# A change to a kernel

A Trainium2 kernel in raw Bass for eight cores. Each change is traced through the code before it is run; then its result is given, and at the end why.

## The inputs

From the reference program:

~~~python
D_MODEL = 2048
BATCH = 16
SEQ = 2048
DEPTH = 2
WIDTH_POOL = D_MODEL // 4
WIDTH_CONV = (3 * D_MODEL) // 8
WIDTH_SGU = D_MODEL - WIDTH_POOL - WIDTH_CONV
POOL_WINDOWS = (2, 4, 8, 16)
N_POOL_GROUPS = len(POOL_WINDOWS)
POOL_GROUP_DIM = WIDTH_POOL // N_POOL_GROUPS
CONV_WIDTH = 31
N_SGU_HEADS = 6
SGU_HEAD_DIM = WIDTH_SGU // N_SGU_HEADS
CHUNK = 128
D_FF = 4 * D_MODEL
IN_WIDTH = WIDTH_POOL + 2 * WIDTH_CONV + 2 * WIDTH_SGU
N_MOD = 6
LN_EPS = 1e-5
ALPHA = (2.0 * DEPTH) ** 0.25
BETA = (8.0 * DEPTH) ** -0.25
MOD_INIT = 0.5
kernel_name = 'hybrid_pool_conv_sgu_deepnorm_block'
def setup_inputs(seed: int = 0) -> dict:
    key = jax.random.key(seed)
    ks = jax.random.split(key, 24)
    f32 = jnp.float32
    nrm = lambda k, shape, s: jax.random.normal(k, shape, f32) * s
    L, D = DEPTH, D_MODEL
    return {
        'x': nrm(ks[0], (BATCH, SEQ, D), 1.0),
        'c': nrm(ks[1], (BATCH, D), 1.0),
        'w_mod': nrm(ks[2], (L, D, N_MOD * D), MOD_INIT * D ** -0.5),
        'b_mod': nrm(ks[3], (L, N_MOD * D), 0.02),
        'w_in': nrm(ks[4], (L, D, IN_WIDTH), D ** -0.5),
        'w_pool': nrm(ks[5], (L, N_POOL_GROUPS, POOL_GROUP_DIM, POOL_GROUP_DIM), POOL_GROUP_DIM ** -0.5),
        'ls_pool': 1.0 + nrm(ks[6], (L, WIDTH_POOL), 0.02),
        'conv_w': nrm(ks[7], (L, CONV_WIDTH, WIDTH_CONV), CONV_WIDTH ** -0.5),
        'conv_b': nrm(ks[8], (L, WIDTH_CONV), 0.02),
        'ln_conv_g': 1.0 + nrm(ks[9], (L, WIDTH_CONV), 0.02),
        'ln_conv_b': nrm(ks[10], (L, WIDTH_CONV), 0.02),
        'w_sgu': nrm(ks[11], (L, N_SGU_HEADS, CHUNK, CHUNK), CHUNK ** -0.5),
        'b_sgu': 1.0 + nrm(ks[12], (L, N_SGU_HEADS, CHUNK), 0.02),
        'ln_sgu_g': 1.0 + nrm(ks[13], (L, WIDTH_SGU), 0.02),
        'ln_sgu_b': nrm(ks[14], (L, WIDTH_SGU), 0.02),
        'w_out': nrm(ks[15], (L, D, D), BETA * D ** -0.5),
        'ln_mix_g': 1.0 + nrm(ks[16], (L, D), 0.02),
        'ln_mix_b': nrm(ks[17], (L, D), 0.02),
        'w_ff1': nrm(ks[18], (L, D, D_FF), D ** -0.5),
        'w_ff2': nrm(ks[19], (L, D_FF, D), BETA * D_FF ** -0.5),
        'ln_ff_g': 1.0 + nrm(ks[20], (L, D), 0.02),
        'ln_ff_b': nrm(ks[21], (L, D), 0.02),
    }
~~~

## The kernel

This version passes the check below. Parts that the changes do not touch are left out, as marked.

~~~python
import numpy as np
import concourse.bass as bass
import concourse.mybir as mybir
from concourse.bass_utils import run_bass_kernel_spmd
from contextlib import ExitStack
F32 = mybir.dt.float32
BF16 = mybir.dt.bfloat16
U8 = mybir.dt.uint8
I32 = mybir.dt.int32
AF = mybir.ActivationFunctionType
ALU = mybir.AluOpType
D = 2048
KC = 16
T = 512
L_ALL = 2
SEQ = 2048
UE = 4096
ZE = 4096
CE = 2560
KE = 2048
NCV = 12
PIECE = 2048
NPIECE = 8
ALPHA = (2.0 * L_ALL) ** 0.25
EPS = 1e-5
EPSM = EPS / (ALPHA * ALPHA)
NCORES = 8
NGC = 192
NMU = NGC // 2
U_A, U_GV, U_ZU, U_OUT, U_F1, U_F2 = 0, 2, 8, 11, 19, 51
NU = 83
NSU = 56
NPASS = 4
NHX = 4
COL = {1: 0, 2: 1, 5: 2, 6: 3, 7: 4, 3: 5, 4: 6}
PPN = (("lncg", 6), ("lncb", 6), ("lnsg", 6), ("lnsb", 6), ("ls", 4),
       ("lnmg", 16), ("lnmb", 16), ("lnfg", 16), ("lnfb", 16), ("cb", 48))
NPP = L_ALL * sum(n for _, n in PPN)
HALO = 4
HW = 64 + HALO
SHM, S1M, GMA, SHF, S1F, GFA = range(6)
NBANK = 6
SUMB, SQB = 6, 7
class Sem:
    def __init__(self, h):
        self.h, self.n = h, 0
class Events:
    def __init__(self, old):
        self.old, self.new = old, {}
    def up(self, sem, by, *names):
        sem.n += by
        for name in names:
            assert name not in self.new, name
            self.new[name] = (sem.h, sem.n)
        return sem.h, by
    def at(self, name):
        if self.old is None:
            return None
        return self.old[name]
class Engine:
    def __init__(self, e, ev):
        self.e, self.ev, self.seen = e, ev, {}
    def wait_ge(self, name):
        got = self.ev.at(name)
        if got is not None and self.seen.get(got[0].name, 0) < got[1]:
            self.e.wait_ge(got[0], got[1])
            self.seen[got[0].name] = got[1]
class Plan:
    def __init__(self, npair):
        self.npair = npair
        self.raw = []
        self.units = []
        self.begin, self.end = {}, {}
        self.rr = 0
        self.uses = [0] * NBANK
        self.turns = {}
        self.f = 0
        self.ln = 0
        self.held = {}
    def bank(self):
        i = self.rr % NBANK
        self.rr += 1
        self.uses[i] += 1
        return i, self.uses[i]
    def turn(self, buf, *names):
        was = self.turns.get(buf, ())
        self.turns[buf] = names
        return was
    def unit(self, kind, g, store=False):
        i = len(self.units)
        self.units.append((kind, g, store))
        self.begin.setdefault(len(self.raw), []).append(i)
        return i
    def done(self, i, *names):
        self.end.setdefault(len(self.raw), []).append((i, names))
    def add(self, *step):
        self.raw.append(step)
    def steps(self):
        out, live, last = [], {}, {}
        freed, fetched, stored = {}, {}, set()
        self.place = {}
        issued = 0
        def fill():
            nonlocal issued
            while issued < len(self.units):
                kind, g, keep = self.units[issued]
                size = 1 if kind == "s" else 4
                busy = {p for i in live for p in self.place[i]}
                spots = [p for p in range(0, NPIECE, size) if not busy & set(range(p, p + size))]
                if not spots:
                    return
                lo = min(spots, key=lambda p: max(last.get(p + d, -1) for d in range(size)))
                cnt = fetched.get((kind, g), 0)
                fetched[(kind, g)] = cnt + 1
                how, store = "load", False
                if kind in ("m", "f"):
                    how = "cast"
                elif kind in ("w", "z"):
                    late = kind == "z" or g % NU < U_F1
                    how = "cast" if cnt <= late else "load"
                    store = how == "cast" and cnt == late
                if store:
                    stored.add(issued)
                self.place[issued] = tuple(range(lo, lo + size))
                was = sorted({w for p in self.place[issued] for w in freed.get(p, ())}, key=str)
                out.append(("unit", issued, kind, g, lo, how, store, was))
                for p in self.place[issued]:
                    last[p] = issued
                live[issued] = True
                issued += 1
        for n, step in enumerate(self.raw):
            for i in self.begin.get(n, ()):
                fill()
                assert issued > i, (i, issued, step)
            out.append(step)
            for i, names in self.end.get(n, ()):
                live.pop(i)
                for p in self.place[i]:
                    freed[p] = tuple(names) + ((("stored", i),) if i in stored else ())
                fill()
        assert issued == len(self.units)
        return out
class Bg:
    def __init__(self, items, s0, s1):
        self.items, self.s0, self.s1, self.done = items, s0, s1, 0
    def pump(self, i):
        want = len(self.items) * (i + 1 - self.s0) / float(self.s1 - self.s0)
        while self.done < len(self.items) and self.done < want:
            self.items[self.done]()
            self.done += 1
    def flush(self):
        while self.done < len(self.items):
            self.items[self.done]()
            self.done += 1
def make_plan(npair):
    P = Plan(npair)
    NP_ = L_ALL * npair
    def mod(u):
        i = P.unit("m", u)
        P.done(i, ("mod_pe", u))
        P.add("mod", u, i, P.bank())
    def stat(n, sub, b, oc, pos):
        si = pos % 2
        sqt = (si, P.turn(("sq", si), ("acq", n, sub, b, pos))) if pos > 0 else None
        prev = P.first.get(b)
        if pos == 0:
            P.first[b] = oc
        P.add("stat", n, sub, b, oc, pos, prev, sqt)
    P.first = {}
    def stats():
        i = P.ln
        P.ln += 1
        return i, P.turn("stat", ("ln_last", i)), P.turn(("t", 0), ("recip", i))
    def main_ln(n, sub, b, extra):
        idx = []
        def begin():
            idx.append(stats())
        items = [lambda: None, lambda: (begin(), P.add("sa", n, sub, b, idx[0])),
                 lambda: P.add("sb", idx[0], float(D), 1), lambda: None, lambda: P.add("sc", idx[0][0])]
        for kc in range(KC):
            items.append(lambda kc=kc: P.add("norm", n, sub, b, kc, idx[0][0]))
            if extra[kc] is not None:
                items.append(extra[kc])
        return items
    def ln_mix(n, b):
        return main_ln(n, 0, b, [lambda kc=kc: P.add("h", n, 1, b, kc) for kc in range(KC)])
    def ln_ff(n, b):
        extra = [None] * KC
        for q in range(4):
            extra[q * 4 + 3] = lambda q=q: P.add("park", n, b, q)
        return main_ln(n, 1, b, extra)
    def hstream(n):
        def ld(i):
            P.add("hld", n, i, P.turn(("hx", i % NHX), ("h", n, 0, i // KC, i % KC)))
        def use(i):
            P.add("huse", n, i)
            if i + NHX < 2 * KC:
                ld(i + NHX)
        return [lambda: [ld(i) for i in range(NHX)]] + [lambda i=i: use(i) for i in range(2 * KC)]
    def plain_ff(n):
        return n % npair == 0
    def pair(n):
        l, p = n // npair, n % npair
        first = p == 0
        plain = plain_ff(n)
        ticks, att, bgs = [], {}, []
        def at(t, fn):
            att.setdefault(t, []).append(fn)
        def held(key, kind, g, begin):
            if begin:
                P.held[key] = P.unit(kind, g)
            return P.held[key]
        def gate(b, c):
            i = held("in", "w", l * NU + U_GV + c, b == 0)
            P.add("gate", n, b, c, i, P.bank(), P.turn(("ft", b), ("val", n, b, c)))
        def val(b, c):
            i = P.held["in"]
            if b == 1:
                P.done(i, ("val_pe", n, 1, c))
            P.add("val", n, b, c, i, P.bank(), P.turn(("hp", b), ("hs", n, b, c)))
        def cload(u):
            P.add("cload", n, u, "cast" if p < 2 else "load", p == 1)
        def conv(u):
            P.add("conv", n, u, P.bank(), P.turn(("co", u % 2), ("cs", n, u)))
            for v in (u + 1,) if u < 3 else (4, 5) if u == 3 else (u + 2,):
                if v < NCV:
                    cload(v)
        def csq(b, c):
            P.add("csq", n, b, c, P.turn(("hp", c % 2), ("cstat", n, b, c)))
        cln = {}
        def cstats(b, c):
            if c == 0:
                cln[b] = stats()
            P.add("cstat", n, b, c, cln[b])
        def conv_ln(b):
            def two(c):
                for k in (c, c + 1):
                    P.add("cnorm", n, b, k, cln[b][0], P.turn(("at", k % 2), ("silu", n, b, k)))
                for k in (c, c + 1):
                    P.add("silu", n, b, k)
            return [lambda: P.add("sb", cln[b], 768.0, 0), lambda: None, lambda: P.add("sc", cln[b][0])] + [
                lambda c=c: two(c) for c in range(0, 6, 2)]
        def pool(b, g):
            i = held("in", "w", l * NU + U_A + g // 2, g % 2 == 0 and b == 0)
            if g % 2 == 1 and b == 1:
                P.done(i, ("a_pe", n, b, g))
            P.add("a", n, b, g, i, P.bank(), P.turn(("at", b), ("pooled", n, b, g), ("ahalo", n, b, g)),
                  P.turn(("ft", 0), ("pooled", n, b, g)), P.turn(("ft", 1), ("pooled", n, b, g)))
        def zv(b, tb, i3):
            i = held("z", "z", l * 3 + i3, b == 0 and tb == 0)
            if b == 1 and tb == 3:
                P.done(i, ("zv_pe", n, b, tb, i3))
            P.add("zv", n, b, tb, i3, i, P.bank())
        def zu(b, h):
            i = held("in", "w", l * NU + U_ZU + h // 2, h % 2 == 0 and b == 0)
            if h % 2 == 1 and b == 1:
                P.done(i, ("zu_pe", n, b, h))
            P.add("zu", n, b, h, i, P.bank())
        def out(b, oc, begin, end):
            i = held("out", "w", l * NU + U_OUT + oc // 2, begin)
            if end:
                P.done(i, ("out_pe", n, b, oc))
            bank = P.bank()
            P.add("out", n, b, oc, i, bank)
            P.add("resid", n, 0, b, oc, bank, 0, True)
            stat(n, 0, b, oc, oc)
        def ff1(b, q, i, half, unit, names):
            j = half * 8 + i
            f = P.f % 2
            P.f += 1
            if names:
                P.done(unit, ("ff1_pe", n, q, b, j), *names[1:])
            P.add("ff1", n, q, b, j, half, unit, P.bank(), f, P.turn(("ft", f), ("f", n, q, b, j)))
        def ff2(b, q, i, half, unit, names):
            oc = half * 8 + i
            if names:
                P.done(unit, ("ff2_pe", n, q, b, oc), *names[1:])
            bank = P.bank()
            P.add("ff2", n, q, b, oc, half, unit, bank)
            P.add("resid", n, 1, b, oc, bank, q, q == NPASS - 1)
            if q == NPASS - 1:
                stat(n, 1, b, oc, 2 * i + half)
        def prep(su, unit):
            P.add("prep", l, su, unit, su % 2, P.turn(("st", su % 2), ("sstored", l, su)))
        def ff1_plain(q):
            def tick(i, b, half, begin, end):
                g = l * NU + U_F1 + q * 8 + i
                kind = "w" if q == 0 else "f"
                unit = held("ff", kind, g, begin)
                su = (q - 1) * 8 + i
                ff1(b, q, i, half, unit, end and ((0,) if q == 0 else (0, ("astored", l, su), ("prep", l, su))))
                if begin and q > 0:
                    prep(su, unit)
                if q == 0 and not plain and b == 1 and half == 1:
                    P.add("fcomb", n, q, i)
# ... lines 296 to 304 left out
        def ff2_plain(q):
            def tick(i, k):
                b, half = k % 2, k // 2
                g = l * NU + U_F2 + q * 8 + i
                su = 24 + q * 8 + i
                unit = held("ff", "f", g, k == 0)
                ff2(b, q, i, half, unit, (0, ("astored", l, su), ("prep", l, su)) if k == 3 else None)
                if k == 0:
                    prep(su, unit)
            for i in range(8):
                for k in range(4):
                    ticks.append(lambda i=i, k=k: tick(i, k))
        class Block:
            def __init__(self, typ, q, i):
                self.typ, self.q, self.i = typ, q, i
                self.su = (q - 1) * 8 + i if typ == 1 else 24 + q * 8 + i
                self.key = (n, typ, q, i)
# ... lines 322 to 353 left out
        def chain(blocks):
            order = []
            for k, blk in enumerate(blocks):
                order += [(blk, 2), (blk, 5)]
                if k:
                    order += [(blocks[k - 1], 7), (blocks[k - 1], 6)]
                order += [(blk, 1), (blk, 4), (blk, 3)]
            order += [(blocks[-1], 7), (blocks[-1], 6)]
            for blk, m in order:
                ticks.append(lambda blk=blk, m=m: blk.product(m))
# ... lines 364 to 370 left out
            at(4 * c + 10, lambda c=c: conv(2 * c + 1))
            for b in range(2):
                at(4 * c + 12, lambda b=b, c=c: P.add("ycload", n, b, c))
        at(4, lambda: cload(0))
        at(31, lambda: P.add("hgsave", n))
        for g in range(4):
            for b in range(2):
# ... lines 378 to 414 left out
        else:
# ... lines 416 to 418 left out
            bgs.append(Bg([lambda k=k: P.add("hcomb2", n, k) for k in range(8)], 132, 164))
            for q in range(NPASS):
                last = len(ticks)
                chain([Block(2, q, i) for i in range(8)]
                      + [Block(1, q + 1, i) for i in range(8) if q + 1 < NPASS])
        if n < NP_ - 1:
            bgs.append(Bg(hstream(n + 1), last + 1, len(ticks) - 2))
# ... lines 426 to 428 left out
        mods = lambda us: [lambda u=u: mod(u) for u in us]
# ... lines 430 to 432 left out
            bgs.append(Bg(mods(range(40, 48)), 108, 158))
        elif l == 0:
            a, z = 48 + 48 * (p - 1) // (npair - 1), 48 + 48 * p // (npair - 1)
            bgs.append(Bg(mods(range(a, z)), 4, 66))
        at(10, lambda: P.add("consts", l, n, P.bank(), P.bank()))
        P.add("constload", l, n)
        P.add("hghalo", n)
        for i, f in enumerate(ticks):
            f()
            for a in att.get(i, ()):
                a()
# ... lines 444 to 447 left out
            b_.flush()
        assert max(att) < len(ticks)
    P.nt = P.nr = 0
    P.add("setup")
    for b in range(2):
        for q in range(4):
            P.add("xload", 0, b, q)
# ... lines 455 to 466 left out
def build_program(npair):
    P = make_plan(npair)
    steps = P.steps()
    old = None
    for _ in range(2):
        nc, old = emit(npair, P, steps, old)
    return nc
def emit(npair, P, steps, old):
    nc = bass.Bass("TRN2", target_bir_lowering=False, dynamic_dma_scratch_size=4096)
    ntile = 2 * npair
    def dram(name, shape, dt, kind):
        return nc.dram_tensor(name, shape, dt, kind=kind).ap()
# ... lines 479 to 495 left out
    ev = Events(old)
    es = ExitStack()
    with es:
        def sem(name):
            return Sem(es.enter_context(nc.semaphore(name)))
        pe, act, dve, pool, sp = (Engine(e, ev) for e in (nc.tensor, nc.scalar, nc.vector, nc.gpsimd, nc.sync))
        pe_done, act_done, dve_done, pool_done = (sem(f"{x}_done") for x in ("pe", "act", "dve", "pool"))
        consts_in = [sem(f"consts_in{i}") for i in range(3)]
        unit_hw = [sem(f"unit_hw{i}") for i in range(NPIECE)]
        unit_sw = [sem(f"unit_sw{i}") for i in range(NPIECE)]
        stored = [sem(f"stored{i}") for i in range(NPIECE)]
        const_in = sem("const_in")
        conv_hw = [sem(f"conv_hw{i}") for i in range(2)]
        conv_sw = [sem(f"conv_sw{i}") for i in range(2)]
        conv_kept = [sem(f"conv_kept{i}") for i in range(2)]
        sum_out = [sem(f"sum_out{i}") for i in range(2)]
        a_out = [sem(f"a_out{i}") for i in range(2)]
        x_in = [sem(f"x_in{i}") for i in range(8)]
        hx_in = [sem(f"hx_in{i}") for i in range(NHX)]
        parked = [sem(f"parked{i}") for i in range(8)]
# ... lines 516 to 519 left out
        ARENA = 225088
        arena = es.enter_context(nc.sbuf_tensor("arena", [128, ARENA], U8))[:, :]
        psum = es.enter_context(nc.psum_tensor("ps", [128, 8 * 512], F32))[:, :]
        banks = [psum[:, i * 512:(i + 1) * 512] for i in range(8)]
        cur = [0]
        def alloc(nbytes):
            lo = (cur[0] + 63) // 64 * 64
            cur[0] = lo + nbytes
            assert cur[0] <= ARENA, cur[0]
            return lo
        def view(lo, dt, n):
            return arena[:, lo:lo + n * (4 if dt in (F32, I32) else 2)].bitcast(dt)
        XO = [alloc(32768) for _ in range(2)]
        HO = [alloc(16384) for _ in range(2)]
        HX0 = alloc(24576)
        F0 = alloc(57344)
# ... lines 536 to 538 left out
        YO = [alloc(16384) for _ in range(2)]
        HGO = [alloc(48 * HW * 2) for _ in range(2)]
        assert HGO[1] - HGO[0] == 48 * HW * 2
        VGO = [alloc(1024) for _ in range(2)]
        ATO = [alloc(528 * 4) for _ in range(2)]
        HPO = [alloc(1024) for _ in range(2)]
        COO = [alloc(1024) for _ in range(2)]
        assert cur[0] <= end_f
        cur[0] = end_f
        VLO = [HX0, HX0 + 6144]
        WKO = HX0 + 12288
        RG = alloc(NPIECE * PIECE)
        sq = [view(alloc(2048), F32, 512) for _ in range(2)]
        ACO = alloc(8192)
        acc = [view(ACO, F32, 512), view(ACO + 4096, F32, 512)]
        acq = [view(ACO + 2048, F32, 512), view(ACO + 6144, F32, 512)]
        rbuf = [view(ACO + 2048 * i, F32, 512) for i in range(4)]
        CVO = [ACO - 2048, ACO - 2048 + 5120]
        tb_ = [view(alloc(2048), F32, 512) for _ in range(2)]
        tmpa = tb_[0]
        ft = [view(alloc(528 * 4), F32, 528) for _ in range(2)]
# ... lines 560 to 583 left out
        fT = [view(F0 + b * 16384, BF16, KC * T).rearrange("p (k t) -> p k t", t=T) for b in range(2)]
        hX = [view(HX0 + m * 8192, BF16, 8 * T).rearrange("p (k t) -> p k t", t=T) for m in range(3)]
        fX = [view(FX0 + m * 8192, BF16, 8 * T).rearrange("p (k t) -> p k t", t=T) for m in range(3)]
        hx_in_buf = [view(HX0 + i * 2048, F32, T) for i in range(NHX)]
        cvw = [view(o, BF16, CE) for o in CVO]
        sums = [view(FX0 + i * 10240, BF16, 5120).rearrange("p (m t) -> p m t", t=1024) for i in range(2)]
        hg = view(HGO[0], BF16, 2 * 48 * HW).rearrange("p (b g t) -> p b g t", b=2, t=HW)
        vln = [view(o, BF16, 4 * 768).rearrange("p (b f) -> p b f", f=768) for o in VLO]
# ... lines 592 to 595 left out
        for nm, cnt in PPN:
            ppo[nm] = (o, cnt)
            o += L_ALL * cnt
        def ppv(nm, l, i0=0, cnt=1):
            o_, per = ppo[nm]
            return pp[:, o_ + l * per + i0:o_ + l * per + i0 + cnt]
        def dsc(m, l, kc, b):
            a = ((l * 6 + m) * 16 + kc) * 2 + b
            return der[:, a:a + 1]
        def mod_at(m, l, kc):
            return ("mod", l * 48 + m * 8 + kc // 2)
        def slot(i, dt, lo, cnt):
            return view(RG + P.place[i][0] * PIECE + lo, dt, cnt)
        def cbuf(u):
            return 0 if u < 4 else u % 2
        def ff1_last(n):
            return ("ff1_pe", n, NPASS - 1, 1, 15) if n % npair == 0 else ("prod", 6, n, 1, NPASS - 1, 7)
        def ff2_last(n):
            return ("ff2_pe", n, NPASS - 1, 1, 15) if n % npair == 0 else ("prod", 6, n, 2, NPASS - 1, 7)
        def operand(m, plain, extra, k):
            if m in (1, 6, 7):
                return extra[(1, 6, 7).index(m)][:, k, :]
            return plain[{2: 0, 5: 1, 4: 0, 3: 1}[m]][:, k + (8 if m in (5, 4) else 0), :]
        def cell(what, i):
            return {"11": (0, i), "12": (1, i), "21": (0, i + 8), "22": (1, i + 8)}[what]
        def vg(b, tb, i3):
            return view((YO[b] + 10240 + tb * 1024, HGO[b] + tb * 1024, VGO[b])[i3], F32, 256)
        def x_rows(n, b):
            return (b * npair + n % npair) * 128
        def pe_program():
            e = pe.e
            def take(bank):
                if bank[1] > 1:
                    pe.wait_ge(("free", bank[0], bank[1] - 1))
                return banks[bank[0]]
# ... lines 631 to 792 left out
        def act_program():
            e = act.e
            def h_op(n, sub, b, kc, src):
                l = n // npair
                msc, msh = ((S1M, SHM), (S1F, SHF))[sub]
                act.wait_ge(mod_at(msc, l, kc))
                act.wait_ge(mod_at(msh, l, kc))
                if sub == 1:
                    act.wait_ge(("zu_pe", n, b, 5))
                elif n > 0:
                    act.wait_ge(ff1_last(n - 1))
                names = [("h", n, sub, b, kc)]
                e.activation(out=hT[b][:, kc, :], in_=src, func=AF.Identity, scale=dsc(msc, l, kc, b),
                             bias=dsc(msh, l, kc, b)).then_inc(*ev.up(act_done, 1, *names))
            for s in steps:
# ... lines 808 to 900 left out
                elif k == "zfin":
                    _, n, b, tb = s
                    sm = small[b * 4 + tb]
                    act.wait_ge(("vshift", n, b, tb))
                    for i3 in range(3):
                        act.wait_ge(("zv", n, b, tb, i3))
                        names = [("zfin", n, b, tb)] if i3 == 2 else []
                        e.activation(out=vln[b][:, tb, i3 * 256:(i3 + 1) * 256], in_=vg(b, tb, i3), func=AF.Identity,
# ... lines 909 to 915 left out
                elif k == "stat":
                    _, n, sub, b, oc, pos, prev, sqt = s
                    act.wait_ge(("xf", n, sub, b, oc))
                    if pos == 0:
                        if n > 0 or sub > 0:
                            act.wait_ge(("sa", n, 0, b) if sub else ("sa", n - 1, 1, b))
                        e.activation(out=acq[b], in_=xT[b][:, oc, :], func=AF.Square).then_inc(
                            *ev.up(act_done, 1, ("sq", n, sub, b, 0)))
# ... lines 924 to 961 left out
        def dve_program():
            e = dve.e
            def ins(i, *names):
                i.then_inc(*ev.up(dve_done, 1, *names))
            for s in steps:
# ... lines 967 to 1103 left out
                elif k == "sgu":
# ... lines 1105 to 1117 left out
                    e.tensor_tensor(out=yT[b][:, 10 + h, :], in0=ft[b][:, 0:T], in1=yT[b][:, 10 + h, :],
                                    op=ALU.mult).then_inc(*ev.up(dve_done, 1, ("sgu", n, b, h)))
                elif k == "resid":
                    _, n, sub, b, oc, bank, q, final = s
# ... lines 1122 to 1135 left out
                        *ev.up(dve_done, 1, ("free", *bank), *names))
                elif k == "hcomb":
                    _, n, kk = s
                    for b in range(2):
                        dve.wait_ge(("h", n, 1, b, kk))
                        dve.wait_ge(("h", n, 1, b, kk + 8))
                    ins(e.tensor_tensor(out=hX[0][:, kk, :], in0=hT[0][:, kk, :], in1=hT[1][:, kk + 8, :], op=ALU.add))
# ... lines 1143 to 1239 left out
                elif k == "ff1":
# ... lines 1241 to 1243 left out
                    e.scalar_tensor_tensor(out=fT[b][:, j, :], in0=banks[bank[0]], scalar=0.0, in1=ft[f][:, 0:T],
                                           op0=ALU.is_gt, op1=ALU.mult).then_inc(
                        *ev.up(dve_done, 1, ("f", n, q, b, j), ("free", *bank)))
        def load(q, eng, s):
            _, i, kind, g, lo, how, store, was = s
            for w in was:
                q.wait_ge(w)
            if kind == "s":
                l, su, m = g
                rows = slice((l * NSU + su) * 128, (l * NSU + su + 1) * 128)
                q.wait_ge(("astored" if m in (3, 4) else "sstored", l, su))
                eng.dma_start(out=slot(i, BF16, 0, 1024),
                              in_=ws_d[rows, COL[m] * 1024:(COL[m] + 1) * 1024]).then_inc(
# ... lines 1257 to 1260 left out
            if how == "cast":
                eng.dma_start(out=slot(i, BF16, 0, UE), in_=f_d[rows, :], max_dma_last_dim=8192).then_inc(
                    *ev.up(unit_sw[lo], 16, ("unit", i)))
            else:
                q.wait_ge(("copy", kind, g))
                eng.dma_start(out=slot(i, BF16, 0, UE), in_=b_d[rows, :]).then_inc(
                    *ev.up(unit_hw[lo], 16, ("unit", i)))
        def conv_load(q, eng, n, u, how):
            l, i = n // npair, cbuf(u)
            if u in (0, 5) and n > 0:
                q.wait_ge(("sa", n - 1, 1, 0 if u == 0 else 1))
                q.wait_ge(("acq", n - 1, 1, 1, KC - 1))
            if u > 0 and u != 5:
                v = u - 1 if u < 5 else u - 2
                q.wait_ge(("conv_pe", n, v))
                if n % npair == 1:
                    q.wait_ge(("ckept", l, v))
            rows = slice((l * NCV + u) * 128, (l * NCV + u + 1) * 128)
            if how == "cast":
                eng.dma_start(out=cvw[i], in_=wcv_d[rows, :], max_dma_last_dim=8192).then_inc(
                    *ev.up(conv_sw[i], 16, ("cunit", n, u)))
            else:
                q.wait_ge(("ckept", l, u))
                eng.dma_start(out=cvw[i], in_=wcvb_d[rows, :]).then_inc(*ev.up(conv_hw[i], 16, ("cunit", n, u)))
        def pool_program():
            e = pool.e
            for s in steps:
# ... lines 1288 to 1295 left out
                elif k == "consts":
                    _, l, n, *two = s
                    w3 = wsm.rearrange("p (a t) -> p a t", t=128)
                    pool.wait_ge(("constload", n))
                    e.affine_select(out=w3, in_=w3, pattern=[[0, 6], [1, 128]], compare_op=ALU.is_ge, fill=0.0,
                                    base=0, channel_multiplier=-1).then_inc(*ev.up(pool_done, 1, ("wsm", n)))
                    pool.wait_ge(("wsm", n))
                    e.tensor_copy(out=wmt.rearrange("p a t -> p (a t)"), in_=wsm).then_inc(
                        *ev.up(pool_done, 1, ("wmt", n)))
                    e.tensor_copy(out=wpb.rearrange("p a t -> p (a t)"), in_=wpf).then_inc(
                        *ev.up(pool_done, 1, ("wpb", n)))
                elif k == "hghalo":
                    _, n = s
                    if n > 0:
                        pool.wait_ge(ff2_last(n - 1))
                        if (n - 1) % npair == 0:
                            pool.wait_ge(("sstored", (n - 1) // npair, NSU - 1))
                            pool.wait_ge(("sstored", (n - 1) // npair, NSU - 2))
                        if n % npair:
                            pool.wait_ge(("hgsave", n - 1))
                    for b in range(2):
                        if n % npair == 0:
# ... lines 1318 to 1321 left out
                elif k == "hgsave":
                    _, n = s
                    pool.wait_ge(("hghalo", n, 1))
                    for b in range(2):
                        for c in range(6):
                            pool.wait_ge(("hgload", n, b, c))
                        names = [("hgsave", n)] if b == 1 else []
                        e.tensor_copy(out=hhalo[:, b], in_=hg[:, b, :, HW - HALO:HW]).then_inc(
                            *ev.up(pool_done, 1, *names))
                elif k == "a":
                    _, n, b, g, i, bank, was, _, _ = s
                    for w in was:
                        pool.wait_ge(w)
                    if n % npair == 0:
                        m = e.memset(aT[b][:, 0:16], 0.0)
                    else:
                        pool.wait_ge(("ahalo", n - 1, b, g))
                        m = e.tensor_copy(out=aT[b][:, 0:16], in_=ahalo[:, b, g])
                    m.then_inc(*ev.up(pool_done, 1, ("athalo", n, b, g)))
# ... lines 1341 to 1367 left out
        def sp_program():
            e = sp.e
            for s in steps:
# ... lines 1371 to 1375 left out
                elif k == "unit":
# ... lines 1377 to 1379 left out
                    elif store:
                        b_d = {"w": wb_d, "z": wzb_d}[kind]
                        sp.wait_ge(("unit", i))
                        e.dma_start(out=b_d[g * 128:(g + 1) * 128, :], in_=slot(i, BF16, 0, UE)).then_inc(
                            *ev.up(stored[lo], 16, ("stored", i), ("copy", kind, g)))
                elif k == "cload":
# ... lines 1386 to 1388 left out
                    elif store:
                        r0 = (n // npair * NCV + u) * 128
                        sp.wait_ge(("cunit", n, u))
                        e.dma_start(out=wcvb_d[r0:r0 + 128, :], in_=cvw[cbuf(u)]).then_inc(
                            *ev.up(conv_kept[cbuf(u)], 16, ("ckept", n // npair, u)))
                elif k == "constload":
                    _, l, n = s
                    if n > 0:
                        sp.wait_ge(("h", n, 0, 1, KC - 1))
                    e.dma_start(out=view(WKO, F32, KE), in_=wk_d[l * 128:(l + 1) * 128, :]).then_inc(
                        *ev.up(const_in, 16, ("constload", n)))
                elif k == "prep":
                    _, l, su, i, st, was = s
                    r0 = (l * NSU + su) * 128
                    sp.wait_ge(("unit", i))
                    for m, at in ((3, 0), (4, 6144)):
                        names = [("astored", l, su)] if m == 4 else []
                        e.dma_start(out=ws_d[r0:r0 + 128, COL[m] * 1024:(COL[m] + 1) * 1024],
                                    in_=slot(i, BF16, at, 1024)).then_inc(*ev.up(a_out[st], 16, *names))
                    sp.wait_ge(("prep", l, su))
                    e.dma_start(out=ws_d[r0:r0 + 128, 0:5120], in_=sums[st].rearrange("p m t -> p (m t)")).then_inc(
                        *ev.up(sum_out[st], 16, ("sstored", l, su)))
                elif k == "xload":
                    _, n, b, q = s
                    r0 = x_rows(n, b)
                    if n > 0:
                        sp.wait_ge(("park", n - 1, b, q))
                    if n >= npair:
                        sp.wait_ge(("park", n - npair, b, q))
                    src = x_d if n < npair else xp_d
                    e.dma_start(out=view(XO[b] + q * 8192, F32, 2048),
                                in_=src[r0:r0 + 128, q * 2048:(q + 1) * 2048]).then_inc(
                        *ev.up(x_in[b * 4 + q], 16, ("xload", n, b, q)))
                elif k == "hld":
                    _, n, i, was = s
                    b, kc = i // KC, i % KC
                    r0 = x_rows(n, b)
                    sp.wait_ge(ff1_last(n - 1))
                    for w in was:
                        sp.wait_ge(w)
                    if n >= npair:
                        sp.wait_ge(("park", n - npair, b, kc // 4))
                    src = x_d if n < npair else xp_d
                    e.dma_start(out=hx_in_buf[i % NHX], in_=src[r0:r0 + 128, kc * T:(kc + 1) * T]).then_inc(
                        *ev.up(hx_in[i % NHX], 16, ("hld", n, i)))
                elif k == "val":
                    _, n, b, c, i, bank, _ = s
                    r0 = (b * 6 + c) * 128
                    sp.wait_ge(("val", n, b, c))
                    if n > 0:
                        sp.wait_ge(("hgload", n - 1, b, c))
                    e.dma_start(out=hs_d[r0:r0 + 128, :].rearrange("(p c) (g s) -> (c g) p s", p=8, g=8),
                                in_=hp[b].rearrange("q (p s) -> q p s", s=64)).then_inc(
                        *ev.up(hs_out[b], 16, ("hs", n, b, c)))
                elif k == "hgload":
                    _, n, b, c = s
                    r0 = (b * 6 + c) * 128
                    sp.wait_ge(("hs", n, b, c))
                    e.dma_start(out=hg[:, b, c * 8:c * 8 + 8, HALO:HW],
                                in_=hs_d[r0:r0 + 128, :].rearrange("q (g s) -> q g s", s=64)).then_inc(
                        *ev.up(hg_in[b * 6 + c], 16, ("hgload", n, b, c)))
                elif k == "conv":
                    _, n, u, bank, _ = s
                    c = u // 2
                    sp.wait_ge(("conv", n, u))
                    if n > 0:
                        sp.wait_ge(("ycload", n - 1, 0, c))
                        sp.wait_ge(("ycload", n - 1, 1, c))
                    e.dma_start(out=cs_d[c * 128:(c + 1) * 128, (u % 2) * 512:(u % 2 + 1) * 512],
# ... lines 1458 to 1472 left out
def _chunk_a(W, col):
    return W[:, col:col + 128].reshape(16, 128, 128).transpose(1, 0, 2).reshape(128, 2048)
# ... lines 1475 to 1516 left out
    def pch(a, n):
        return f(a).reshape(L_ALL, n, 128).transpose(2, 0, 1).reshape(128, -1)
# ... lines 1519 to 1523 left out
    wk = np.concatenate([np.concatenate([f(inp["w_sgu"])[l].transpose(2, 0, 1).reshape(128, 768),
                                         f(inp["w_pool"])[l].transpose(1, 0, 2).reshape(128, 512),
                                         np.broadcast_to(f(inp["b_sgu"])[l].reshape(1, 768), (128, 768))], axis=1)
                         for l in range(L_ALL)], axis=0)
    return dict(wsl=wsl, wz=wz, wcv=wcv, wk=np.ascontiguousarray(wk), wmod=wmod, bmod=bmod, pp=pp), cT
def _tile(x):
    B, S_, D_ = x.shape
    return np.ascontiguousarray(x.reshape(B, S_ // T, T, KC, 128).transpose(0, 1, 4, 3, 2).reshape(-1, KC * T))
def _untile(y, S_):
    return y.reshape(-1, S_ // T, 128, KC, T).transpose(0, 1, 4, 3, 2).reshape(-1, S_, D)
def _maps(inputs, ncores):
    x = np.asarray(inputs["x"], dtype=np.float32)
    sh, cT = _prep_shared(inputs)
    maps = []
    for r in range(ncores):
        m = dict(sh)
        m["x"] = _tile(x[2 * r:2 * r + 2])
        m["c2"] = np.ascontiguousarray(cT[:, :, 2 * r:2 * r + 2].reshape(128, 32))
        maps.append(m)
    return maps
def kernel(**inputs):
    B, S_, D_ = inputs["x"].shape
    maps = _maps(inputs, NCORES)
    nc = build_program(S_ // T)
    res = run_bass_kernel_spmd(nc, maps, core_ids=list(range(NCORES)))
    return np.concatenate([_untile(np.asarray(res.results[r]["y"], dtype=np.float32), S_)
                           for r in range(NCORES)], axis=0)
~~~

## The check

Each version is built for the chip and then run in the instruction-level simulator with its race detector on. The run must end, and the outputs must be finite and agree with the reference within bounds. A version can fail by a data race, a semaphore race, a deadlock, NaN or inf, wrong values, a read of memory that it has not written, or a refusal by the build. The simulator fills memory that was never written with NaN and refuses most reads of bytes that still belong to an earlier tile.

## Change 1, to the kernel above

~~~diff
--- before.py
+++ after.py
@@ -21,6 +21,7 @@
 NCV = 12
 PIECE = 2048
 NPIECE = 8
+SPARE = {"v": (8,), "c": (12,), "k": (16,), "f": (20, 24, 28, 32, 36, 40)}
 ALPHA = (2.0 * L_ALL) ** 0.25
 EPS = 1e-5
 EPSM = EPS / (ALPHA * ALPHA)
@@ -77,6 +78,13 @@
         self.f = 0
         self.ln = 0
         self.held = {}
+        self.windows, self.shut = [], {}
+    def lend(self, part, *names):
+        self.windows.append([part, len(self.raw), names, None, None])
+    def take_back(self, part, key):
+        w = [w for w in self.windows if w[0] == part][-1]
+        w[3:] = [len(self.raw), key]
+        self.shut.setdefault(key, [])
     def bank(self):
         i = self.rr % NBANK
         self.rr += 1
@@ -96,10 +104,12 @@
     def add(self, *step):
         self.raw.append(step)
     def steps(self):
-        out, live, last = [], {}, {}
-        freed, fetched, stored = {}, {}, set()
+        out, live, last, gone = [], {}, {}, {}
+        freed, fetched, stored, lent = {}, {}, set(), {}
         self.place = {}
         issued = 0
+        now = 0
+        end_at = {i: n for n, got in self.end.items() for i, _ in got}
         def fill():
             nonlocal issued
             while issued < len(self.units):
@@ -107,16 +117,30 @@
                 size = 1 if kind == "s" else 4
                 busy = {p for i in live for p in self.place[i]}
                 spots = [p for p in range(0, NPIECE, size) if not busy & set(range(p, p + size))]
+                home = {}
+                if size == 4:
+                    for w in self.windows:
+                        if w[1] <= now and end_at[issued] < w[3]:
+                            for p in SPARE[w[0]]:
+                                if p not in busy:
+                                    spots.append(p)
+                                    home[p] = w
                 if not spots:
                     return
                 lo = min(spots, key=lambda p: max(last.get(p + d, -1) for d in range(size)))
+                if lo in home:
+                    w = home[lo]
+                    if lent.get(lo) is not w:
+                        lent[lo] = w
+                        freed[lo] = w[2]
+                    self.shut[w[4]].append(issued)
                 cnt = fetched.get((kind, g), 0)
                 fetched[(kind, g)] = cnt + 1
                 how, store = "load", False
                 if kind in ("m", "f"):
                     how = "cast"
                 elif kind in ("w", "z"):
-                    late = kind == "z" or g % NU < U_F1
+                    late = (kind == "z" or g % NU < U_F1) and g < (3 if kind == "z" else NU)
                     how = "cast" if cnt <= late else "load"
                     store = how == "cast" and cnt == late
                 if store:
@@ -128,7 +152,11 @@
                     last[p] = issued
                 live[issued] = True
                 issued += 1
+        opens = {w[1] for w in self.windows}
         for n, step in enumerate(self.raw):
+            now = n
+            if n in opens:
+                fill()
             for i in self.begin.get(n, ()):
                 fill()
                 assert issued > i, (i, issued, step)
@@ -137,8 +165,10 @@
                 live.pop(i)
                 for p in self.place[i]:
                     freed[p] = tuple(names) + ((("stored", i),) if i in stored else ())
+                gone[i] = freed[self.place[i][0]]
                 fill()
         assert issued == len(self.units)
+        self.shut = {key: sorted({w for i in got for w in gone[i]}, key=str) for key, got in self.shut.items()}
         return out
 class Bg:
     def __init__(self, items, s0, s1):
@@ -219,12 +249,12 @@
                 P.done(i, ("val_pe", n, 1, c))
             P.add("val", n, b, c, i, P.bank(), P.turn(("hp", b), ("hs", n, b, c)))
         def cload(u):
-            P.add("cload", n, u, "cast" if p < 2 else "load", p == 1)
+            keep = 1 if l == 0 else 0
+            P.add("cload", n, u, "cast" if p <= keep else "load", p == keep)
         def conv(u):
             P.add("conv", n, u, P.bank(), P.turn(("co", u % 2), ("cs", n, u)))
-            for v in (u + 1,) if u < 3 else (4, 5) if u == 3 else (u + 2,):
-                if v < NCV:
-                    cload(v)
+            if u + 2 < NCV:
+                cload(u + 2)
         def csq(b, c):
             P.add("csq", n, b, c, P.turn(("hp", c % 2), ("cstat", n, b, c)))
         cln = {}
@@ -371,7 +401,8 @@
             at(4 * c + 10, lambda c=c: conv(2 * c + 1))
             for b in range(2):
                 at(4 * c + 12, lambda b=b, c=c: P.add("ycload", n, b, c))
-        at(4, lambda: cload(0))
+        at(2, lambda: P.take_back("c", ("cv0", n)) if n % npair == 1 else None)
+        at(2, lambda: [cload(0), cload(1)])
         at(31, lambda: P.add("hgsave", n))
         for g in range(4):
             for b in range(2):
@@ -419,6 +450,7 @@
             bgs.append(Bg([lambda k=k: P.add("hcomb2", n, k) for k in range(8)], 132, 164))
             for q in range(NPASS):
                 last = len(ticks)
+                ff1_end = ("prod", 6, n, 1, NPASS - 1, 7)
                 chain([Block(2, q, i) for i in range(8)]
                       + [Block(1, q + 1, i) for i in range(8) if q + 1 < NPASS])
         if n < NP_ - 1:
@@ -433,10 +465,23 @@
             bgs.append(Bg(mods(range(40, 48)), 108, 158))
         elif l == 0:
             a, z = 48 + 48 * (p - 1) // (npair - 1), 48 + 48 * p // (npair - 1)
-            bgs.append(Bg(mods(range(a, z)), 4, 66))
+            bgs.append(Bg(mods(range(a, a + 8)), 2, 36))
+            bgs.append(Bg(mods(range(a + 8, z)), 70, 112))
         at(10, lambda: P.add("consts", l, n, P.bank(), P.bank()))
+        if n == 0:
+            P.take_back("c", ("cv0", 0))
+            P.take_back("k", ("wk", 0))
+            P.take_back("f", ("hg", 0))
         P.add("constload", l, n)
         P.add("hghalo", n)
+        at(45, lambda: P.take_back("v", ("vln", n)))
+        at(69, lambda: [P.lend(part, ("sgu", n, 0, 5), ("sgu", n, 1, 5)) for part in "vck"])
+        if not plain:
+            at(115, lambda: [P.take_back(part, ("hx", n)) for part in "vck"])
+            if n < NP_ - 1:
+                at(last, lambda: P.lend("v", ff1_end))
+        else:
+            at(last, lambda: P.take_back("k", ("hst", n + 1)))
         for i, f in enumerate(ticks):
             f()
             for a in att.get(i, ()):
@@ -448,6 +493,8 @@
             b_.flush()
         assert max(att) < len(ticks)
     P.nt = P.nr = 0
+    for part in "vckf":
+        P.lend(part)
     P.add("setup")
     for b in range(2):
         for q in range(4):
@@ -501,9 +548,10 @@
         pe, act, dve, pool, sp = (Engine(e, ev) for e in (nc.tensor, nc.scalar, nc.vector, nc.gpsimd, nc.sync))
         pe_done, act_done, dve_done, pool_done = (sem(f"{x}_done") for x in ("pe", "act", "dve", "pool"))
         consts_in = [sem(f"consts_in{i}") for i in range(3)]
-        unit_hw = [sem(f"unit_hw{i}") for i in range(NPIECE)]
-        unit_sw = [sem(f"unit_sw{i}") for i in range(NPIECE)]
-        stored = [sem(f"stored{i}") for i in range(NPIECE)]
+        spare = [p for part in SPARE.values() for p in part]
+        unit_hw = {i: sem(f"unit_hw{i}") for i in [*range(NPIECE), *spare]}
+        unit_sw = {i: sem(f"unit_sw{i}") for i in [0, 4, *spare]}
+        stored = {i: sem(f"stored{i}") for i in [0, 4, *spare]}
         const_in = sem("const_in")
         conv_hw = [sem(f"conv_hw{i}") for i in range(2)]
         conv_sw = [sem(f"conv_sw{i}") for i in range(2)]
@@ -546,14 +594,14 @@
         assert cur[0] <= end_f
         cur[0] = end_f
         VLO = [HX0, HX0 + 6144]
-        WKO = HX0 + 12288
+        WKO = HX0 + 13312
         RG = alloc(NPIECE * PIECE)
         sq = [view(alloc(2048), F32, 512) for _ in range(2)]
         ACO = alloc(8192)
         acc = [view(ACO, F32, 512), view(ACO + 4096, F32, 512)]
         acq = [view(ACO + 2048, F32, 512), view(ACO + 6144, F32, 512)]
         rbuf = [view(ACO + 2048 * i, F32, 512) for i in range(4)]
-        CVO = [ACO - 2048, ACO - 2048 + 5120]
+        CVO = [HX0 + 8192, ACO - 2048]
         tb_ = [view(alloc(2048), F32, 512) for _ in range(2)]
         tmpa = tb_[0]
         ft = [view(alloc(528 * 4), F32, 528) for _ in range(2)]
@@ -584,7 +632,7 @@
         fT = [view(F0 + b * 16384, BF16, KC * T).rearrange("p (k t) -> p k t", t=T) for b in range(2)]
         hX = [view(HX0 + m * 8192, BF16, 8 * T).rearrange("p (k t) -> p k t", t=T) for m in range(3)]
         fX = [view(FX0 + m * 8192, BF16, 8 * T).rearrange("p (k t) -> p k t", t=T) for m in range(3)]
-        hx_in_buf = [view(HX0 + i * 2048, F32, T) for i in range(NHX)]
+        hx_in_buf = [view(HX0 + 16384 + i * 2048, F32, T) for i in range(NHX)]
         cvw = [view(o, BF16, CE) for o in CVO]
         sums = [view(FX0 + i * 10240, BF16, 5120).rearrange("p (m t) -> p m t", t=1024) for i in range(2)]
         hg = view(HGO[0], BF16, 2 * 48 * HW).rearrange("p (b g t) -> p b g t", b=2, t=HW)
@@ -604,10 +652,12 @@
             return der[:, a:a + 1]
         def mod_at(m, l, kc):
             return ("mod", l * 48 + m * 8 + kc // 2)
+        def home(p):
+            return RG + p * PIECE if p < NPIECE else HX0 + (p - 8) * PIECE if p < 20 else F0 + (p - 20) * PIECE
         def slot(i, dt, lo, cnt):
-            return view(RG + P.place[i][0] * PIECE + lo, dt, cnt)
+            return view(home(P.place[i][0]) + lo, dt, cnt)
         def cbuf(u):
-            return 0 if u < 4 else u % 2
+            return u % 2
         def ff1_last(n):
             return ("ff1_pe", n, NPASS - 1, 1, 15) if n % npair == 0 else ("prod", 6, n, 1, NPASS - 1, 7)
         def ff2_last(n):
@@ -902,6 +952,11 @@
                     _, n, b, tb = s
                     sm = small[b * 4 + tb]
                     act.wait_ge(("vshift", n, b, tb))
+                    act.wait_ge(("conv_pe", n, NCV - 2))
+                    for w in P.shut[("vln", n)]:
+                        act.wait_ge(w)
+                    if n in (1, npair):
+                        act.wait_ge(("ckept", n // npair, NCV - 2))
                     for i3 in range(3):
                         act.wait_ge(("zv", n, b, tb, i3))
                         names = [("zfin", n, b, tb)] if i3 == 2 else []
@@ -1136,6 +1191,8 @@
                         *ev.up(dve_done, 1, ("free", *bank), *names))
                 elif k == "hcomb":
                     _, n, kk = s
+                    for w in P.shut[("hx", n)]:
+                        dve.wait_ge(w)
                     for b in range(2):
                         dve.wait_ge(("h", n, 1, b, kk))
                         dve.wait_ge(("h", n, 1, b, kk + 8))
@@ -1267,13 +1324,18 @@
                     *ev.up(unit_hw[lo], 16, ("unit", i)))
         def conv_load(q, eng, n, u, how):
             l, i = n // npair, cbuf(u)
-            if u in (0, 5) and n > 0:
-                q.wait_ge(("sa", n - 1, 1, 0 if u == 0 else 1))
+            if u == 0:
+                if n > 0:
+                    q.wait_ge(ff1_last(n - 1))
+                for w in P.shut.get(("cv0", n), ()):
+                    q.wait_ge(w)
+            if u == 1 and n > 0:
+                q.wait_ge(("sa", n - 1, 1, 0))
                 q.wait_ge(("acq", n - 1, 1, 1, KC - 1))
-            if u > 0 and u != 5:
-                v = u - 1 if u < 5 else u - 2
+            if u > 1:
+                v = u - 2
                 q.wait_ge(("conv_pe", n, v))
-                if n % npair == 1:
+                if n in (1, npair):
                     q.wait_ge(("ckept", l, v))
             rows = slice((l * NCV + u) * 128, (l * NCV + u + 1) * 128)
             if how == "cast":
@@ -1306,6 +1368,8 @@
                         *ev.up(pool_done, 1, ("wpb", n)))
                 elif k == "hghalo":
                     _, n = s
+                    for w in P.shut.get(("hg", n), ()):
+                        pool.wait_ge(w)
                     if n > 0:
                         pool.wait_ge(ff2_last(n - 1))
                         if (n - 1) % npair == 0:
@@ -1395,6 +1459,9 @@
                     _, l, n = s
                     if n > 0:
                         sp.wait_ge(("h", n, 0, 1, KC - 1))
+                    else:
+                        for w in P.shut[("wk", 0)] + P.shut[("cv0", 0)]:
+                            sp.wait_ge(w)
                     e.dma_start(out=view(WKO, F32, KE), in_=wk_d[l * 128:(l + 1) * 128, :]).then_inc(
                         *ev.up(const_in, 16, ("constload", n)))
                 elif k == "prep":
@@ -1424,6 +1491,8 @@
                     b, kc = i // KC, i % KC
                     r0 = x_rows(n, b)
                     sp.wait_ge(ff1_last(n - 1))
+                    for w in P.shut.get(("hst", n), ()):
+                        sp.wait_ge(w)
                     for w in was:
                         sp.wait_ge(w)
                     if n >= npair:
~~~

### Trace

1. The diff, in order.
- `SPARE`: weight slots 8, 12, 16 and 20..40, four 2048-byte pieces each.
- `lend`, `take_back`, `steps`: windows in which `fill()` may place a size-4 unit in a spare slot. `shut[key]` collects the release names of units placed there.
- `late`: fewer casts in layer 1.
- `cload`/`conv`: the two conv buffers now strictly alternate, with loads at u+2.
- Ticks: take-backs at 2, 45, 115 and `last`; lends at 69 and `last`; the mods are split.
- Semaphores `unit_hw`, `unit_sw`, `stored` become dicts.
- Layout: `WKO`, `CVO`, `hx_in_buf` move; `home()` maps slots to bytes.
- Waits: `zfin`, `hcomb`, `conv_load`, `hghalo`, `constload`, `hld`.

2. Byte map relative to `HX0` (24576 bytes).
- `vln`: 0..6144 and 6144..12288.
- `cvw[0]`: 8192..13312.
- `WKO`: 13312..21504 (KE=2048 fp32 is 8192 bytes).
- `hx_in_buf`: 16384..24576.
- Slot 8 ("v"): 0..8192. Slot 12 ("c"): 8192..16384. Slot 16 ("k"): 16384..24576.
- Slots 20..40: `F0`+0..49152, inside 57344.

Slot 12 therefore overlaps both `cvw[0]` and the first 3072 bytes of `WKO`. Slot 16 overlaps `WKO` and `hx_in_buf`. `cvw[1]` ends at `ACO`+3072, inside `acc`/`acq`, as the old pair did.

3. Are all keys and windows well formed? "v" is closed at tick 45 of every pair. "c" and "k" opened at 69 close at 115 in a non-plain pair. In a plain pair "k" closes at `last` and "c" at tick 2 of the next pair, where `n % npair == 1`. The last pair, 7, is non-plain and closes all three at 115, while its extra `lend("v")` is skipped by `n < NP_ - 1`. No `w[3]` stays None. `P.shut[("hx", n)]` is read only by `hcomb`, a step of non-plain pairs, and those create it. That closes.

4. Do the semaphore dicts cover every index? Casts and stores come from size-4 kinds, placed at 0, 4 or a spare; `unit_sw` and `stored` hold `[0, 4, *spare]`. Size-1 "s" units use `unit_hw` 0..7. The count is 17+11+11=39 where 24 stood; the Trainium skill gives 256 per core, so this growth of 15 is modest.

5. Conv loads. u=0 and u=1 go out at tick 2, then u+2 after conv u. For u>1 the wait is `conv_pe` of u-2, the same buffer. Where the previous copy was stored, `n in (1, npair)` waits `ckept` of u-2. With npair=4, layer 0 stores at p=1 (n=1) and layer 1 at p=0 (n=4), so the set matches `keep`. `cvw[0]` overlaps `vln`, and `zfin` waits `conv_pe` 10 and that `ckept`. u=1 waits `sa` and the last `acq`, which cover its bytes in the accumulators. Closed by those lines.

6. Pair 0. `constload` waits `P.shut[("wk", 0)] + P.shut[("cv0", 0)]`, i.e. the users of slots 16 and 12, before writing `WKO`. `hghalo` waits the "hg" users before the F region. So the author treats slot 12 as a hazard for `WKO` here.

7. Question: is the same hazard guarded at n=1 and n=5, the pairs after the plain ones? The window for "c" opens at tick 69 of plain pair 0 (or 4). Its take-back is the `at(2, ...)` line of pair 1 (or 5). `P.add("constload", l, n)` is added before the tick loop of that pair, so it precedes the take-back. Its guard for n>0 is only `sp.wait_ge(("h", n, 0, 1, KC - 1))`. The names in `shut[("cv0", n)]` are waited only in `conv_load` at u=0, later in the step list.

8. Does any late unit sit in slot 12? `fill()` accepts it if `end_at[issued] < w[3]`, and w[3] lies at tick 2 of the next pair, so every final `ff2_plain` unit qualifies. The assignment of `last` in the plain branch is left out; taken, as `take_back("k", ("hst", n+1))` suggests, as the start of the last ff2 pass, units of that pass may use slots 0, 4, 8 and 12 but not 16. Each unit ends at its k=3 tick and the freed slot goes to the next unit. When i=3 ends, i=7 is issued, and 4, 5, 6, 7 are live together in the four slots. One of the four holds slot 12. The gate unit of the next pair ends past tick 2 and cannot take it, so that unit is the last occupant.

9. What reads that unit's bytes? `prep` on SP issues two DMAs from the slot; m=4 reads `slot(i, BF16, 6144, 1024)`, taken by `view` as a byte offset: `HX0`+14336..16384. `constload` writes `HX0`+13312..21504. The overlap is 2048 bytes. The PE reads the slot as well, in `ff2` for both halves; its operand lines are left out.

10. Is the m=4 read complete before `constload`? Its completion name is `astored`. The SP program waits `unit` and `prep` and then issues the sum DMA; it does not wait `astored` there. The printed waiters of `astored` are the "s" loads, which belong to the non-plain stage, and the slot's next user through `was`, which for slot 12 does not exist before the take-back. `cv0` carries `astored`, but at n=1 u=0 is a cast, and at n=5 its load comes after `constload` in the steps. Both DMAs start from SP, yet the Trainium skill's DMA page says two DMAs through the same engine are not ordered by the queue, and nothing orders the 16 engines.

11. Could ("h", n, 0, 1, 15) imply it indirectly? `hld` waits `ff1_last(n - 1)`, the slot-16 users and buffer turns. `hstream` spans `last+1` to `len(ticks)-2`, so its final `huse` falls at tick len-3. ACT has by then passed `stat` steps up to that tick, which follows PE work and not the `astored` DMA. If the unit in slot 12 is i=7, its half-1 products at ticks len-2 and len-1 are not even covered on the PE side. In that case the PE edge is missing.

12. Remaining places. `hcomb` waits "hx" before overwriting `hX`. `hld` waits "hst" for slot 16, covering `WKO`'s upper part through the `h` chain. "v" relent with `ff1_end` follows the last use of `hX[0]` as an ff1 operand, and `zfin` waits "vln" before writing. No cyclic wait shows in the printed lines: the added waits name work placed earlier in the steps.

13. Weighing. The slot-12 window reaching past `constload` is likely an unordered write against PE reads of the same SBUF bytes, met first at the change from pair 0 to pair 1. Stale timing might leave the values right, but the race detector is forecast to report the pair of accesses. The forecast is a data race.

Verdict before the run: it fails with a data race (chance of passing: 9 in 100).

### Result

The version failed with a semaphore race.

~~~text
SemaphoreRace: SP (I-85658) increments semaphore 155:a_out0 from 32 to 48 and is not ordered after Pool (I-81607)'s wait for it >= 32, which can be met by SP (I-85648) (incremented it to 16), SP (I-85649) (incremented it to 32) and also by SP (I-85649) (incremented it to 32) and this update: on hardware the wait may pass after either.
~~~

## Trying a fix

`a_out0` belongs to SP's `prep` DMAs with even `st`: two of 16 give `astored` at 32, and the next even prep raises it to 48. Pool's wait for 32 can take one DMA of the first pair plus this one. Formerly two ring slots made the next even unit's load likely wait for `astored`; spots chosen from `SPARE` break that link. SP must therefore wait for its own pair before another prep, whatever the slot. Waiting after the sum DMA does so without assuming an order of `su`.

The slot-12 hazard of steps 7 to 10 needs its own edge: `constload` must wait for the slot's PE users too. Likewise no printed accumulator writer waits for the store of conv unit 11, which now also occurs at n=4; `zfin` can supply that wait.

~~~diff
--- before.py
+++ after.py
@@ -402,5 +402,4 @@
             for b in range(2):
                 at(4 * c + 12, lambda b=b, c=c: P.add("ycload", n, b, c))
-        at(2, lambda: P.take_back("c", ("cv0", n)) if n % npair == 1 else None)
         at(2, lambda: [cload(0), cload(1)])
         at(31, lambda: P.add("hgsave", n))
@@ -473,4 +472,6 @@
             P.take_back("k", ("wk", 0))
             P.take_back("f", ("hg", 0))
+        elif n % npair == 1:
+            P.take_back("c", ("cv0", n))
         P.add("constload", l, n)
         P.add("hghalo", n)
@@ -958,4 +959,5 @@
                     if n in (1, npair):
                         act.wait_ge(("ckept", n // npair, NCV - 2))
+                        act.wait_ge(("ckept", n // npair, NCV - 1))
                     for i3 in range(3):
                         act.wait_ge(("zv", n, b, tb, i3))
@@ -1460,7 +1462,6 @@
                     if n > 0:
                         sp.wait_ge(("h", n, 0, 1, KC - 1))
-                    else:
-                        for w in P.shut[("wk", 0)] + P.shut[("cv0", 0)]:
-                            sp.wait_ge(w)
+                    for w in [*P.shut.get(("wk", n), ()), *P.shut.get(("cv0", n), ())]:
+                        sp.wait_ge(w)
                     e.dma_start(out=view(WKO, F32, KE), in_=wk_d[l * 128:(l + 1) * 128, :]).then_inc(
                         *ev.up(const_in, 16, ("constload", n)))
@@ -1476,4 +1477,5 @@
                     e.dma_start(out=ws_d[r0:r0 + 128, 0:5120], in_=sums[st].rearrange("p m t -> p (m t)")).then_inc(
                         *ev.up(sum_out[st], 16, ("sstored", l, su)))
+                    sp.wait_ge(("astored", l, su))
                 elif k == "xload":
                     _, n, b, q = s
~~~

Every later increment of either `a_out` semaphore is issued after SP has seen the previous pair complete, so no wait can count across pairs. The earlier take-back makes `shut` hold only units that end before `constload`, so its new waits name earlier work and should close the slot-12 overlap without a cycle. Space and semaphore totals stay unchanged. The main risk is another hazard of the moved layout in left-out lines, which the first message hid. Chance of passing: 66 in 100.

The patched version passed the check.

The run confirms that the semaphore race is gone; the patched version was not run on a chip. The SP wait in `prep` cures it with more order than needed: later SP DMAs cannot be issued while the pair lands. One `a_out` semaphore per slot would need no such wait, because a slot's next load already waits for its last `astored`; this was not run. The `constload` and `zfin` hunks were not tested alone, and the latter guesses at left-out waiters. "which now also occurs at n=4" misstates the change: the layer-1 store moved from n=5 to n=4.

## Why change 1 failed

The deciding rule is in the message and on the Trainium skill's DMA page: a wait on a semaphore shared by DMAs in flight can pass early, unless the later increment is ordered after the wait or after the increments it counted. Before the change, reuse of slots 0 and 4 gave that order through `sp.wait_ge(("unit", i))`. A chip could be harmed (not run): Pool could overwrite bytes that the `m=3` DMA still reads.

The trace in hindsight. Step 10 had the lines in hand: it noted that SP "does not wait `astored` there" and that the slot's next user waits through `was`. It used this only for the bytes under `constload` and never asked what `.then_inc(*ev.up(a_out[st], 16, *names))` shares between units. Step 4 counted the three semaphore families the diff rewrote and passed over `a_out`, whose size of 2 matched the two old slots. `P.turn(("st", su % 2), ...)` with `SPARE` would have shown up to five slots against two semaphores.

Step 13's forecast that the detector would report a data race is what proved false. Its "met first at the change from pair 0 to pair 1" is wrong too: the reported race is already inside pair 0.

Step 5's "Closed by those lines" claims more than the print shows: no printed line orders the store of conv unit 11, now made at n=4, before the accumulator bytes under `cvw[1]` are written again. Whether a left-out line does is open.

The second fault is the slot-12 unit against `constload` in pair 5: the take-back is at tick 2 and `constload` waits no release name there. No run shows it alone; the patched version takes the slot back before `constload` and waits for its users. Step 8 assumes where `last` is set, which is left out, but that decides only whether slot 16 is open as well; the window of slot 12 reaches tick 2 either way.

To carry over. When a change adds buffer slots, check every DMA semaphore shared in rotation among the users of those slots: the next increment must still be ordered after the wait for the previous value or after the increments it counted, an order that reuse of the old slot may have supplied.
